# A change to a kernel

A Trainium2 kernel in raw Bass. Each change is traced through the code before it is run; then its result is given, and at the end why.

## The inputs

From the reference program:

~~~python
D_MODEL = 1024
BATCH = 1
SEQ = 256
DEPTH = 1
EPS = 1e-6
CHUNK = 128
SSD_INNER = D_MODEL
SSD_HEADDIM = 64
SSD_HEADS = SSD_INNER // SSD_HEADDIM
SSD_GROUPS = 2
SSD_STATE = 128
SSD_CONV = 4
SSD_CONV_DIM = SSD_INNER + 2 * SSD_GROUPS * SSD_STATE
LRU_WIDTH = D_MODEL
LRU_BLOCKS = 4
LRU_BLOCK = LRU_WIDTH // LRU_BLOCKS
LRU_CONV = 4
LRU_C = 8.0
RET_HEADS = 4
RET_QK_DIM = D_MODEL // (2 * RET_HEADS)
RET_V_DIM = D_MODEL // RET_HEADS
RET_WIDTH = RET_HEADS * RET_V_DIM
ROPE_BASE = 10000.0
FFN_DIM = 3 * D_MODEL
FFN_CONV = 3
N_BRANCHES = 3
IN_SPLITS = (SSD_INNER, SSD_CONV_DIM, SSD_HEADS, LRU_WIDTH, LRU_WIDTH,
             RET_HEADS * RET_QK_DIM, RET_HEADS * RET_QK_DIM, RET_WIDTH, RET_WIDTH,
             N_BRANCHES * D_MODEL)
IN_PROJ_DIM = sum(IN_SPLITS)
DEPTH_2 = 2
CTX_LEN = 256
GRID_W = 64
CONV_W = D_MODEL // 4
CONV_K = 31
MLSTM_DH = 64
MLSTM_W = D_MODEL // 4
MLSTM_HEADS = MLSTM_W // MLSTM_DH
MLSTM_CHUNK = 64
DIFF_DH = 64
Q_BLOCK = 128
def setup_inputs(seed=0):
    out = dict(first_inputs(seed))
    for name, value in second_inputs(seed + 1).items():
        if name != "x":
            out[name + "_2"] = value
    return out
def setup_inputs(seed=0):
    import zlib
    import numpy as np
    out = dict(_drawn_inputs(seed))
    spreads = {}
    factors = {'ssd_conv_b': 3.247,
     'ssd_norm': 4.365,
     'lru_b_a': 8.0,
     'lru_b_i': 8.0,
     'norm_ffn': 3.254,
     'ffn_conv_b': 4.229,
     'norm1_g_2': 5.349,
     'norm2_g_2': 4.538,
     'conv_b_2': 7.593,
     'conv_ln_g_2': 8.0,
     'conv_ln_b_2': 8.0,
     'mlstm_norm_g_2': 8.0,
     'diff_norm_g_2': 7.104,
     'final_g_2': 2.966}
    for name, (base, spread) in spreads.items():
        noise = np.random.default_rng([zlib.crc32(name.encode()), seed]).standard_normal(out[name].shape)
        drawn = base * np.exp(spread * noise) if base else spread * noise
        out[name] = jnp.asarray(drawn.astype(out[name].dtype))
    for name, factor in factors.items():
        out[name] = (out[name] * factor).astype(out[name].dtype)
    return out
~~~

## The kernel

This version passes the check below. Parts that the changes do not touch are left out, as marked.

~~~python
import math
from contextlib import ExitStack
import numpy as np
# ... lines 4 to 9 stand in the diff
AX = mybir.AxisListType
P = 128
D = 1024
KT = D // P
T = 256
# ... lines 15 to 20 stand in the diff
RET_H = 4
LRU_O = 8
ML_H, ML_D = 4, 64
DF_H = 4
CONV_K = 31
PEER_H, TOPK, NK = 8, 16, 128
# ... lines 27 to 29 left out
    at = 0
# ... lines 31 to 44 left out
SMALL, N_SMALL = small_columns()
# ... lines 46 to 57 stand in the diff
def shape_tables():
# ... lines 59 to 64 stand in the diff
    i = np.arange(P)
    put(c, CONST, "ident", np.eye(P, dtype=f))
    put(c, CONST, "iota", np.tile(i.astype(f), (P, 1)))
# ... lines 68 to 82 stand in the diff
        sel[h, h] = 1.0
# ... lines 84 to 96 left out
    n = np.arange(T)
# ... lines 98 to 104 stand in the diff
    def take(self, *shape):
# ... lines 106 to 114 left out
def linker(eng, sem):
    n = [0]
    def link(ins):
        n[0] += 1
# ... lines 119 to 137 stand in the diff
        blocks_done = ctx.enter_context(nc.semaphore("blocks_done"))
        def cc(name):
            o, n = CONST[name]
            return CS[:, o:o + n]
# ... lines 142 to 147 stand in the diff
        order += [(w_lru, i) for i in range(4)]
# ... lines 149 to 182 left out
        def arrived(pe, n, it=None):
            value = 16 * (n // NS + 1)
            pe.wait_ge(w_ready[n % NS], value if it is None else it * 16 + value)
        def col(n, kt, width=P):
            return ring[:, n % NS, kt * width:(kt + 1) * width]
        def product(pe, n, out_ap, rhs, it=None):
            arrived(pe, n, it)
            for kt in range(KT):
                mm = pe.matmul(out_ap, col(n, kt), rhs(kt), start=(kt == 0), stop=(kt == KT - 1))
            mm.then_inc(blocks_done, 1)
# ... lines 193 to 208 left out
        def rms_phase(jobs, count=0):
            with Phase("squares", "sums", "inverse", "roots", "v_chain", "normed") as (
# ... lines 211 to 215 left out
                def _(sp):
                    stream(sp, count)
# ... lines 218 to 236 left out
                def _(dve):
                    link = linker(dve, v_chain)
                    for j, (src, dst, gain, shift) in enumerate(jobs):
# ... lines 240 to 246 left out
                        if shift is not None:
                            dve.wait_ge(normed, KT * (j + 1))
# ... lines 249 to 260 stand in the diff
            def _(sp):
                sp.dma_start(CS[:, :], consts).then_inc(loaded, 16)
                sp.dma_start(SM[:, :], smalls).then_inc(loaded, 16)
                sp.dma_start(X[:, :, :, :], x).then_inc(loaded, 16)
                stream(sp, 0)
                sp.wait_ge(loaded, 48)
            @block.vector
            def _(dve):
                dve.memset(ones[:, :], 1.0)
        def xl(kt):
            return X[:, kt, 1, :]
        def hl(kt):
            return H[:, kt, 1, :]
# ... lines 274 to 281 stand in the diff
            return TB[:, o:o + n]
        xbc = A.take(12, T)
        xl_conv = A.take(8, T)
# ... lines 285 to 303 left out
        n0 = used[0]
        with Phase("tables_in", "by_act", "by_dve", "dt_sum", "a_chain", "v_chain", "dt_soft", "dt_read") as (
                block, tables_in, by_act, by_dve, dt_sum, a_chain, v_chain, dt_soft, dt_read):
            sems = {"act": by_act, "dve": by_dve}
# ... lines 308 to 315 stand in the diff
                    mm = pe.matmul(bank[4][0:SSD_H, 0:T], sm("w_dt")[:, kt * SSD_H:(kt + 1) * SSD_H], hl(kt),
# ... lines 317 to 345 left out
            def _(act):
# ... lines 347 to 352 left out
                for b in range(20, 84):
                    f, dst, i = kinds[b]
                    if b == 36:
                        for c in range(12):
                            act.wait_ge(by_dve, c + 1)
                            act.activation(xbc[:, c, :], xbc[:, c, :], ACT.Silu)
# ... lines 359 to 366 stand in the diff
        seg = A.take(2, 384)
# ... lines 368 to 370 left out
        with Phase("small_t", "xs_t", "cb_ps", "bc_ps", "y_ps", "yt_ps", "v_small", "v_xs", "v_cb", "v_seg",
# ... lines 372 to 375 left out
            def _(sp):
                stream(sp, 0)
# ... lines 378 to 431 left out
            def _(dve):
# ... lines 433 to 438 left out
                for t in range(TT):
                    dve.wait_ge(xs_t, t + 1)
                    for c in range(2):
                        dve.tensor_tensor(
                            xs_tok[:, t, c * 512:(c + 1) * 512].rearrange("p (h e) -> p h e", e=SSD_P),
                            bank[2 * t + c][:, :].rearrange("p (h e) -> p h e", e=SSD_P),
                            dt_tok[:, t, c * 8:(c + 1) * 8].unsqueeze(2).to_broadcast([P, 8, SSD_P]),
# ... lines 446 to 452 stand in the diff
                    if h >= 2:
# ... lines 454 to 459 left out
                for h in range(SSD_H):
# ... lines 461 to 463 left out
                    dve.tensor_tensor(seg[:, h % 2, :], seg[:, h % 2, :], cb[:, h // 8, :], ALU.mult).then_inc(v_m, 1)
# ... lines 465 to 469 left out
                dve.tensor_tensor(xbc[:, 0:8, :], xbc[:, 0:8, :], z_gate, ALU.mult)
# ... lines 471 to 478 stand in the diff
        sp_l = A.take(3, 8)
        n0 = used[0]
        with Phase("v_c", "a_lam", "v_r", "a_r", "a_sp", "v_sp", "gates_ps", "a_gates", "a_exp", "v_u2",
# ... lines 482 to 486 left out
            def _(sp):
                stream(sp, 4)
# ... lines 489 to 533 left out
            def _(dve):
# ... lines 535 to 548 left out
                for o in range(LRU_O):
# ... lines 550 to 553 left out
# ... lines 554 to 561 stand in the diff
        sc = A.take(2, 384)
        y_ret = A.take(8, T)
        ysq = A.take(2, 2, T)
        rs_r = A.take(RET_H, T)
        with Phase("rot_ps", "v_rot", "rotated", "vt_ps", "a_vt", "sc_ps", "v_sc", "y_ps", "a_y", "a_sq", "norm_ps",
# ... lines 567 to 571 left out
            def _(sp):
                stream(sp, 0)
            @block.tensor
            def _(pe):
# ... lines 576 to 582 stand in the diff
# ... lines 583 to 633 left out
            def _(dve):
# ... lines 635 to 651 left out
                for h in range(RET_H):
                    dve.wait_ge(a_root, h + 1)
# ... lines 654 to 661 stand in the diff
# ... lines 662 to 664 left out
            def _(sp):
                stream(sp, 24)
            @block.tensor
            def _(pe):
                for b in range(24):
                    evac_wait(pe, {"dve": by_dve}, ["dve"] * 24, b, 4)
                    product(pe, n0 + b, bank[b % 4][:, 0:T], lambda kt: branches[b // 8][:, kt, :])
# ... lines 672 to 685 left out
        def residual(n, rhs, gain=None, streams=(1,), kgroups=1):
# ... lines 687 to 689 left out
            with Phase("by_dve") as (block, by_dve):
                @block.sync
                def _(sp):
                    stream(sp, n * kgroups)
# ... lines 694 to 706 left out
                def _(dve):
                    for d in range(n):
                        dve.wait_ge(blocks_done, n0 + (d + 1) * kgroups)
                        for j, s in enumerate(streams):
                            ps = bank[d % 4][:, j * T:(j + 1) * T]
                            if gain is None:
                                dve.tensor_tensor(X[:, d, s, :], X[:, d, s, :], ps, ALU.add).then_inc(by_dve, 1)
                            else:
                                dve.scalar_tensor_tensor(X[:, d, s, :], ps, gain(d, s), X[:, d, s, :], ALU.mult,
# ... lines 716 to 723 stand in the diff
        n0 = used[0]
        with Phase("v_conv", "a_gelu", "by_dve", "v_chain") as (block, v_conv, a_gelu, by_dve, v_chain):
            @block.sync
            def _(sp):
                stream(sp, 48)
            @block.tensor
            def _(pe):
                for b in range(48):
                    if b >= 6:
                        pe.wait_ge(by_dve if b % 2 else v_conv, (b - 6) // 2 + 1)
                    product(pe, n0 + b, bank[b % 6][:, 0:T], hl)
            @block.scalar
            def _(act):
                for i in range(FFN_T):
                    act.wait_ge(v_conv, i + 1)
                    act.activation(f[:, i, :], f[:, i, :], ACT.Gelu_apprx_tanh).then_inc(a_gelu, 1)
# ... lines 740 to 742 left out
                def up(i):
                    dve.wait_ge(a_gelu, i + 1)
                    dve.wait_ge(blocks_done, n0 + 2 * i + 2)
                    dve.tensor_tensor(f[:, i, :], f[:, i, :], bank[(2 * i + 1) % 6][:, 0:T], ALU.mult).then_inc(by_dve, 1)
# ... lines 747 to 760 left out
# ... lines 761 to 768 stand in the diff
            streams = (1,) if last else (0, 1)
# ... lines 770 to 782 left out
                def _(sp):
                    stream(sp, 48)
                @block.scalar
                def _(act):
                    act.activation(cond.rearrange("p a b -> p (a b)"), sm("cond"), ACT.Silu).then_inc(a_cond, 1)
                    act.wait_ge(v_lam, 1)
                    act.activation(lam2, lam2, ACT.Exp).then_inc(a_lam, 1)
                @block.tensor
                def _(pe):
                    pe.wait_ge(a_cond, 1)
                    with pe.Fori(0, 48 // NS) as it:
                        for u in range(NS):
                            product(pe, n0 + u, bank[0][:, bass.ds(it * (2 * NS) + 2 * u, 2)], lambda kt: cond[:, kt, :], it)
# ... lines 796 to 812 left out
            def norm_jobs(gain, first, ss):
# ... lines 814 to 821 stand in the diff
# ... lines 822 to 828 left out
            kinds += [(ACT.Copy, m, i) for m in (mq, mk, mv) for i in range(2)]
# ... lines 830 to 839 stand in the diff
                @block.tensor
                def _(pe):
                    for b in range(25):
                        evac_wait(pe, {"act": by_act, "dve": by_dve}, evac, b, 6)
                        product(pe, n0 + b, bank[b % 6][:, :], lambda kt: H[:, kt, :, :].rearrange("p s t -> p (s t)"))
# ... lines 845 to 872 left out
                def _(sp):
                    stream(sp, 0)
# ... lines 875 to 945 left out
            with Phase("zeroed", "a_soft", "v_lf", "v_state", "a_en", "tok_ps", "v_tok", "vt_ps", "v_vt", "bc_ps",
# ... lines 947 to 951 left out
                def _(sp):
                    stream(sp, 0)
                @block.gpsimd
                def _(pool):
                    pool.memset(Bt, 0.0)
                    pool.memset(Mx, 0.0)
                    pool.memset(v_aug, 1.0)
                    pool.memset(on, 1.0).then_inc(zeroed, 1)
# ... lines 960 to 979 left out
                def _(pe):
# ... lines 981 to 995 left out
                    for h in range(ML_H):
                        r = slice((h % 2) * 64, (h % 2) * 64 + 64)
# ... lines 998 to 1004 stand in the diff
                                      start=True, stop=True).then_inc(sc_ps, 1)
                        for d in range(2):
                            if h:
                                pe.wait_ge(v_h, 2 * (h - 1) + d + 1)
                            pe.wait_ge(v_w, 8 * h + 4 * (d + 1))
# ... lines 1010 to 1022 left out
                def _(dve):
# ... lines 1024 to 1047 left out
                    for h in range(ML_H):
# ... lines 1049 to 1058 left out
                        for d in range(2):
                            for st in range(4):
# ... lines 1061 to 1064 left out
                                for lo, hi in spans(d, st):
                                    w = dve.tensor_tensor(wb[:, d, st, lo:hi], wb[:, d, st, lo:hi],
                                                          bank[2 + st][:, lo:hi], ALU.mult)
# ... lines 1068 to 1074 stand in the diff
                            a, nt = tiles[0], len(tiles)
# ... lines 1076 to 1102 left out
                    for b in range(2):
# ... lines 1104 to 1111 stand in the diff
            E = A.take(2, 2, 2 * T)
# ... lines 1113 to 1118 left out
            with Phase("rot_ps", "v_rot", "rotated", "vt_ps", "a_vt", "sc_ps", "v_max", "a_exp", "v_p", "pt_ps",
# ... lines 1120 to 1126 left out
                def _(sp):
                    sp.dma_start(ax_t.rearrange("p a b -> p (a b)"), axial).then_inc(rotated, 16)
                    stream(sp, 0)
                @block.tensor
                def _(pe):
# ... lines 1132 to 1138 stand in the diff
                        for tt in range(4):
# ... lines 1140 to 1206 left out
                def _(dve):
# ... lines 1208 to 1244 left out
                    for h in range(DF_H):
                        dve.wait_ge(norm_ps, h + 1)
                        link(dve.tensor_scalar(drs[:, h % 2, t0:], bank[h % 2][:, t0:], 1.0 / P, EPS, ALU.mult, ALU.add))
                        dve.reciprocal(drs[:, h % 2, t0:], drs[:, h % 2, t0:]).then_inc(v_inv, 1)
# ... lines 1249 to 1260 stand in the diff
            peer_mark = A.at
# ... lines 1262 to 1266 left out
                def _(sp):
                    sp.dma_start(KK.rearrange("p a b -> p (a b)"), keys2[l]).then_inc(keys_in, 16)
                    stream(sp, 8)
                    sp.wait_ge(keys_in, 16)
# ... lines 1271 to 1278 left out
                def _(act):
                    for b in range(8):
                        act.wait_ge(blocks_done, n0 + b + 1)
                        act.activation(qT[:, b, t0:], bank[b % 4][:, t0:], ACT.Copy).then_inc(by_act, 1)
# ... lines 1283 to 1293 left out
            half = A.take(2, PEER_H, TOPK)
# ... lines 1295 to 1305 stand in the diff
                        tt = route[n]
                        if n:
                            pe.wait_ge(a_s, 4 * n)
# ... lines 1309 to 1342 left out
                def _(dve):
# ... lines 1344 to 1358 left out
                    for n, tt in enumerate(route):
# ... lines 1360 to 1384 left out
                        dve.tensor_tensor(top, top, zsum[:, 1, :].unsqueeze(2).to_broadcast([P, PEER_H, TOPK]),
                                          ALU.subtract).then_inc(v_diff, 1)
                        dve.wait_ge(a_e, n + 1)
                        link(dve.tensor_reduce(zsum[:, 0, :], top, AX.X, ALU.add))
                        link(dve.reciprocal(zsum[:, 0, :], zsum[:, 0, :]))
# ... lines 1390 to 1407 stand in the diff
                            dve.tensor_scalar(hotA[:, u, :], cc("iota"), rows_[:, bass.ds(t, 1)], wts[:, bass.ds(t, 1)],
                                              ALU.is_equal, ALU.mult)
                            dve.tensor_scalar(hotB[:, u, :], cc("iota"), cols_[:, bass.ds(t, 1)], None,
                                              ALU.is_equal).then_inc(v_hot, 1)
# ... lines 1412 to 1418 left out
                    def _(pe):
# ... lines 1420 to 1429 left out
                        with pe.Fori(1, T // 16) as it:
                            for g in range(4):
                                group = lambda t, g=g: it * 4 + g
# ... lines 1433 to 1500 stand in the diff
                        for c in range(2):
                            for t in range(TT):
                                act.activation(y_tok[:, t, c * 512:(c + 1) * 512], bank[2 * t + c][:, :],
                                               ACT.Copy).then_inc(a_y, 1)
                    @block.tensor
                    def _(pe):
                        for b in range(8):
# ... lines 1508 to 1512 left out
                            mm.then_inc(t_ps, 1)
                    @block.vector
                    def _(dve):
                        for b in range(8):
# ... lines 1517 to 1524 stand in the diff
            @block.sync
            def _(sp):
                sp.dma_start(out, H[:, :, 1, :]).then_inc(stored, 16)
                sp.wait_ge(stored, 16)
# ... lines 1529 to 1535 left out
def lay_out(i):
    z = np.zeros
    sm = z((P, N_SMALL), np.float32)
    def put(name, a):
        o, n = SMALL[name]
        sm[:a.shape[0], o:o + n] = a.reshape(a.shape[0], n)
# ... lines 1542 to 1566 left out
    lru = [i[n][0].reshape(4, 2, P, 2, P).transpose(2, 0, 3, 1, 4).reshape(P, 2, D).transpose(1, 0, 2)
           for n in ("lru_w_a", "lru_w_i")]
# ... lines 1569 to 1602 left out
        uv = np.empty((2 * NK, P, D), np.float32)
        uv[0] = U[0]
# ... lines 1605 to 1608 left out
# ... lines 1609 to 1632 stand in the diff
~~~

## The check

Each version is built for the chip and then run in the instruction-level simulator with its race detector on. The run must end, and the outputs must be finite and agree with the reference within bounds. A version can fail by a data race, a semaphore race, a deadlock, NaN or inf, wrong values, a read of memory that it has not written, or a refusal by the build. The simulator fills memory that was never written with NaN and refuses most reads of bytes that still belong to an earlier tile.

## Change 1, to the kernel above

~~~diff
--- before.py
+++ after.py
@@ -4,6 +4,7 @@
 import concourse.bass as bass
 from concourse import mybir
 F32 = mybir.dt.float32
+F32R = mybir.dt.float32r
 U32 = mybir.dt.uint32
 ALU = mybir.AluOpType
 ACT = mybir.ActivationFunctionType
@@ -15,6 +16,7 @@
 TT = T // P
 EPS = 1e-6
 NS = 4
+NH = 3
 SLOT = D
 FFN_T = 3 * D // P
 SSD_H, SSD_P = 16, 64
@@ -46,12 +48,13 @@
 def const_columns():
     cols = {}
     at = 0
-    for name, n in (("ident", P), ("iota", P), ("rot", P), ("causal", 384), ("anti", P), ("selm", ML_H * P),
-                    ("iota16", 16)):
+    for name, n in (("ident", P), ("iota", P), ("iota16", 16)):
         cols[name] = (at, n)
         at += n
     return cols, at
 CONST, N_CONST = const_columns()
+MIX = {"rot": (0, P), "causal": (P, 384), "anti": (512, P), "selm": (640, ML_H * P)}
+N_MIX = 640 + ML_H * P
 TABLE = {"sel": (0, SSD_H * P), "ret_cos": (2048, T), "ret_sin": (2304, T), "retk_cos": (2560, T),
          "retk_sin": (2816, T), "ret_mask": (3072, RET_H * 384)}
 N_TABLE = 3072 + RET_H * 384
@@ -59,6 +62,7 @@
     f = np.float32
     c = np.zeros((P, N_CONST), f)
     t = np.zeros((P, N_TABLE), f)
+    m = np.zeros((P, N_MIX), f)
     def put(a, cols, name, v):
         o, n = cols[name]
         a[:v.shape[0], o:o + n] = v.reshape(v.shape[0], n)
@@ -68,15 +72,15 @@
     rot = np.zeros((P, P), f)
     rot[i[1::2], i[0::2]] = -1.0
     rot[i[0::2], i[1::2]] = 1.0
-    put(c, CONST, "rot", rot)
+    put(m, MIX, "rot", rot)
     tri = (i[None, :] >= i[:, None]).astype(f)
-    put(c, CONST, "causal", np.concatenate([tri, np.ones((P, P), f), tri], 1))
-    put(c, CONST, "anti", (i[None, :] <= i[:, None]).astype(f))
+    put(m, MIX, "causal", np.concatenate([tri, np.ones((P, P), f), tri], 1))
+    put(m, MIX, "anti", (i[None, :] <= i[:, None]).astype(f))
     selm = np.zeros((36, ML_H, P), f)
     for r in range(ML_H):
         selm[r, r] = 1.0
         selm[32 + r, r] = 1.0
-    put(c, CONST, "selm", selm)
+    put(m, MIX, "selm", selm)
     put(c, CONST, "iota16", np.tile(np.arange(16, dtype=f), (P, 1)))
     sel = np.zeros((SSD_H, SSD_H, P), f)
     for h in range(SSD_H):
@@ -98,7 +102,7 @@
     inv = (10000.0 ** (-np.arange(0, 32, 2, dtype=f) / f(32))).astype(f)
     ang = np.concatenate([(n // 64).astype(f)[:, None] * inv, (n % 64).astype(f)[:, None] * inv], -1).T
     rope = np.stack([np.tile(np.repeat(np.cos(ang), 2, 0), (2, 1)), np.tile(np.repeat(np.sin(ang), 2, 0), (2, 1))], 1)
-    return {"consts": c, "tables": t, "axial": rope.astype(f).reshape(P, 2 * T)}
+    return {"consts": c, "mix_tables": m, "tables": t, "axial": rope.astype(f).reshape(P, 2 * T)}
 class Space:
     def __init__(self, tensor, size):
         self.tensor, self.size, self.at = tensor, size, 0
@@ -119,19 +123,25 @@
         ins.then_inc(sem, 1)
         eng.wait_ge(sem, n[0])
     return link
-def build(nc, x, smalls, consts, tables, axial, w_in1, w_lru, w_br, w_o1, w_f1, w_f2, ada, w_in2,
-          w_out2, w_q2, keys2, uv, out, dump=None, stop=None):
+def build(nc, x, smalls, consts, mix_tables, tables, axial, w_in1, w_lru, w_br, w_o1, w_f1, w_f2, ada, w_in2,
+          w_out2, w_q2, keys2, uv, out):
     ctx = ExitStack()
     with ctx:
         def sb(name, shape):
             return ctx.enter_context(nc.sbuf_tensor(name, shape, F32))
-        ring = sb("ring", [P, NS, SLOT])
+        def pair_of(name, shape):
+            at = (nc.sbuf_base + 31) // 32 * 32
+            return sb(name, shape), nc.alloc_sbuf_tensor_at(name + "_r", shape, F32R, offset=at)
+        ring, ring_lo = pair_of("ring", [P, NS, SLOT])
+        ring_hi = ctx.enter_context(nc.sbuf_tensor("ring_hi", [P, NH, SLOT], F32R))
         X = sb("X", [P, KT, 2, T])
-        H = sb("H", [P, KT, 2, T])
+        H, H_r = pair_of("H", [P, KT, 2, T])
+        spill = nc.dram_tensor("spill", (P, KT, T), F32, kind="Internal").ap()
         CS = sb("CS", [P, N_CONST])
         SM = sb("SM", [P, N_SMALL])
         ones = sb("ones", [P, P])
-        n_arena = 38000
+        n_arena = 36248
+        arena_at = (nc.sbuf_base + 31) // 32 * 32
         arena = sb("arena", [P, n_arena])
         bank = [ctx.enter_context(nc.psum_tensor(f"bank{i}", [P, 512], F32)) for i in range(8)]
         w_ready = [ctx.enter_context(nc.semaphore(f"w_ready{i}")) for i in range(NS)]
@@ -142,6 +152,9 @@
         def sm(name):
             o, n = SMALL[name]
             return SM[:, o:o + n]
+        def mx(name):
+            o, n = MIX[name]
+            return MT[:, o:o + n]
         ident = cc("ident")
         order = []
         order += [(w_in1, i) for i in range(84)]
@@ -249,12 +262,6 @@
                             for kt in range(KT):
                                 dve.tensor_scalar(dst(kt), dst(kt), shift(kt), None, ALU.add)
                 A.at = mark
-        def finish(src, width):
-            with Phase("dumped") as (block, dumped):
-                @block.sync
-                def _(sp):
-                    sp.dma_start(dump[:, 0:width], src).then_inc(dumped, 16)
-                    sp.wait_ge(dumped, 16)
         A = Space(arena, n_arena)
         with Phase("loaded") as (block, loaded):
             @block.sync
@@ -274,8 +281,7 @@
         def column(name, first=0):
             return lambda kt: sm(name)[:, first + kt:first + kt + 1]
         rms_phase([(xl, hl, column("norm_mix"), None)])
-        if stop == "rms":
-            return finish(H[:, :, 1, :], 2048)
+        MT = A.take(N_MIX)
         TB = A.take(N_TABLE)
         def table(name):
             o, n = TABLE[name]
@@ -308,8 +314,9 @@
             @block.sync
             def _(sp):
                 sp.dma_start(TB, tables).then_inc(tables_in, 16)
+                sp.dma_start(MT, mix_tables).then_inc(tables_in, 16)
                 stream(sp, 84)
-                sp.wait_ge(tables_in, 16)
+                sp.wait_ge(tables_in, 32)
             @block.tensor
             def _(pe):
                 for kt in range(KT):
@@ -359,8 +366,6 @@
                     act.wait_ge(blocks_done, n0 + b + 1)
                     act.activation(dst[:, i, :], bank[b % 4][:, 0:T], f).then_inc(by_act, 1)
         used[0] += 84
-        if stop == "proj":
-            return finish(xbc, 3072)
         A.at = mixer_mark
         xs_tok = A.take(TT, D)
         cb = A.take(2, 384)
@@ -446,7 +451,7 @@
                             ALU.mult).then_inc(v_xs, 1)
                 for g in range(2):
                     dve.wait_ge(cb_ps, g + 1)
-                    dve.tensor_tensor(cb[:, g, :], bank[5 + g][:, 0:384], cc("causal"), ALU.mult).then_inc(v_cb, 1)
+                    dve.tensor_tensor(cb[:, g, :], bank[5 + g][:, 0:384], mx("causal"), ALU.mult).then_inc(v_cb, 1)
                 dve.wait_ge(v_cb, 2)
                 def segment(h):
                     dve.wait_ge(bc_ps, h + 1)
@@ -471,8 +476,6 @@
         y_ssd = xbc
         A.at = mixer_mark
         rms_phase([(lambda kt: xbc[:, kt, :], lambda kt: xbc[:, kt, :], column("ssd_norm"), None)])
-        if stop == "ssd":
-            return finish(xbc[:, 0:8, :], 2048)
         A.at = mixer_mark
         r_g = A.take(8, T)
         i_g = A.take(8, T)
@@ -554,8 +557,6 @@
                     dve.tensor_tensor(xl_conv[:, o, :], u, y_gate[:, o, :], ALU.mult)
         used[0] += 4
         y_lru = xl_conv
-        if stop == "lru":
-            return finish(xl_conv, 2048)
         A.at = mixer_mark
         v_tok = A.take(TT, D)
         tmp = A.take(2, T)
@@ -576,7 +577,7 @@
                 for n, (q, _) in enumerate(qk):
                     if n >= 2:
                         pe.wait_ge(v_rot, n - 1)
-                    pe.matmul(bank[n % 2][:, 0:T], cc("rot"), q, start=True, stop=True).then_inc(rot_ps, 1)
+                    pe.matmul(bank[n % 2][:, 0:T], mx("rot"), q, start=True, stop=True).then_inc(rot_ps, 1)
                 for b in range(8):
                     if b >= 2:
                         pe.wait_ge(a_vt, b - 1)
@@ -654,8 +655,6 @@
                     y = y_ret[:, 2 * h:2 * h + 2, :]
                     link(dve.tensor_tensor(y, y, rs_r[:, h, :].unsqueeze(1).to_broadcast([P, 2, T]), ALU.mult))
                     dve.tensor_tensor(y, y, g_gate[:, 2 * h:2 * h + 2, :], ALU.mult)
-        if stop == "ret":
-            return finish(y_ret, 2048)
         merged = z_gate
         n0 = used[0]
         with Phase("by_dve", "v_chain") as (block, by_dve, v_chain):
@@ -716,8 +715,6 @@
                                                          ALU.add).then_inc(by_dve, 1)
             used[0] += n * kgroups
         residual(8, lambda kt: merged[:, kt, :])
-        if stop == "mix":
-            return finish(X[:, :, 1, :], 2048)
         A.at = 0
         rms_phase([(xl, hl, column("norm_ffn"), None)])
         f = A.take(FFN_T, T)
@@ -761,8 +758,6 @@
         residual(8, lambda kt: f[:, kt, :], kgroups=3)
         A.at = 0
         rms_phase([(xl, xl, column("norm_final"), None)])
-        if stop == "block1":
-            return finish(X[:, :, 1, :], 2048)
         for l in range(LAYERS):
             last = l == LAYERS - 1
             lam_init = 0.8 - 0.6 * math.exp(-0.3 * l)
@@ -814,8 +809,7 @@
                 return [((lambda kt, s=s: X[:, kt, s, :]), (lambda kt, s=s: H[:, kt, s, :]),
                          (lambda kt, s=s: gain[:, kt, s:s + 1]), (lambda kt, s=s: mod[:, first + kt, s:s + 1])) for s in ss]
             rms_phase(norm_jobs(gain1, 0, (0, 1)))
-            if stop == f"norm{l}":
-                return finish(H[:, :, :, :], 4096)
+            MT = A.take(N_MIX)
             mix = A.take(8, 2 * T)
             mix_mark = A.at
             u_pad = A.take(2, 2, T + CONV_K - 1)
@@ -830,10 +824,12 @@
             kinds += [(ACT.Copy, m, i) for m in (dq, dk, dv) for i in range(4)]
             evac = ["dve" if isinstance(k[0], str) else "act" for k in kinds]
             n0 = used[0]
-            with Phase("by_act", "by_dve", "padded", "v_gate") as (block, by_act, by_dve, padded, v_gate):
+            with Phase("by_act", "by_dve", "padded", "tables_in") as (block, by_act, by_dve, padded, tables_in):
                 @block.sync
                 def _(sp):
+                    sp.dma_start(MT, mix_tables).then_inc(tables_in, 16)
                     stream(sp, 25)
+                    sp.wait_ge(tables_in, 16)
                 @block.gpsimd
                 def _(pool):
                     pool.memset(u_pad, 0.0).then_inc(padded, 1)
@@ -998,7 +994,7 @@
                         if h:
                             pe.wait_ge(v_w, 8 * h)
                         for d in range(2):
-                            pe.matmul(bank[d][:, t0:], cc("selm")[32 * d:32 * d + 4, h * P:(h + 1) * P],
+                            pe.matmul(bank[d][:, t0:], mx("selm")[32 * d:32 * d + 4, h * P:(h + 1) * P],
                                       Mx[32 * d:32 * d + 4, t0:], start=True, stop=True).then_inc(bc_ps, 1)
                         for st in range(4):
                             pe.matmul(bank[2 + st][:, t0:], mk[r, h // 2, st * P:(st + 1) * P], mq[r, h // 2, t0:],
@@ -1068,7 +1064,7 @@
                                 if diag:
                                     link(w)
                                     w = dve.tensor_tensor(wb[:, d, st, st * P:(st + 1) * P], wb[:, d, st, st * P:(st + 1) * P],
-                                                          cc("anti") if d else cc("causal")[:, 0:P], ALU.mult)
+                                                          mx("anti") if d else mx("causal")[:, 0:P], ALU.mult)
                                 w.then_inc(v_w, 1)
                         for d in range(2):
                             c = 32 * d + h
@@ -1104,8 +1100,6 @@
                         dve.wait_ge(ht_ps, b + 1)
                         dve.scalar_tensor_tensor(mix[:, 2 + b, t0:], bank[b][:, t0:], sm(f"ml_norm{l}"), mo[:, b, t0:],
                                                  ALU.mult, ALU.mult)
-            if stop == f"ml{l}":
-                return finish(mix, 4096)
             A.at = conv_mark
             dv_tok = A.take(4, 4 * P)
             tmp = A.take(2, T)
@@ -1132,7 +1126,7 @@
                     for n, q in enumerate(qk):
                         if n >= 2:
                             pe.wait_ge(v_rot, n - 1)
-                        pe.matmul(bank[n % 2][:, 0:T], cc("rot"), q, start=True, stop=True).then_inc(rot_ps, 1)
+                        pe.matmul(bank[n % 2][:, 0:T], mx("rot"), q, start=True, stop=True).then_inc(rot_ps, 1)
                     for b in range(4):
                         if b >= 2:
                             pe.wait_ge(a_vt, b - 1)
@@ -1249,12 +1243,8 @@
                         dve.wait_ge(a_root, h + 1)
                         dve.scalar_tensor_tensor(mix[:, 4 + h, t0:], yd[:, h, t0:], dg, drs[:, h % 2, t0:],
                                                  ALU.mult, ALU.mult)
-            if stop == f"mixers{l}":
-                return finish(mix, 4096)
             A.at = mix_mark
             residual(8, lambda kt: mix[:, kt, t0:], gain=lambda d, s: mod[:, 16 + d, s:s + 1], streams=streams)
-            if stop == f"mix{l}":
-                return finish(X[:, :, :, :], 4096)
             A.at = layer_mark
             rms_phase(norm_jobs(gain2, 24, streams))
             R = [A.take(3, T) for _ in streams]
@@ -1295,11 +1285,14 @@
             found = A.take(3, PEER_H * TOPK)
             zsum = A.take(2, PEER_H)
             route = tiles
-            with Phase("s_ps", "a_s", "v_read", "v_diff", "a_e", "v_found", "t_ps", "a_t", "v_chain") as (
-                    block, s_ps, a_s, v_read, v_diff, a_e, v_found, t_ps, a_t, v_chain):
+            with Phase("s_ps", "a_s", "v_read", "v_diff", "a_e", "v_found", "t_ps", "a_t", "v_chain", "spilled") as (
+                    block, s_ps, a_s, v_read, v_diff, a_e, v_found, t_ps, a_t, v_chain, spilled):
                 @block.sync
                 def _(sp):
                     stream(sp, 0)
+                    if not last:
+                        sp.dma_start(spill, H[:, :, 1, :]).then_inc(spilled, 16)
+                        sp.wait_ge(spilled, 16)
                 @block.tensor
                 def _(pe):
                     def scores(n):
@@ -1390,18 +1383,22 @@
                         dve.tensor_tensor(found[:, 2, :].rearrange("p (h k) -> p h k", k=TOPK), top,
                                           zsum[:, 0, :].unsqueeze(2).to_broadcast([P, PEER_H, TOPK]),
                                           ALU.mult).then_inc(v_found, 1)
-            if stop == f"route{l}":
-                return finish(arena[:, 160:160 + 4096], 4096)
             for j, s in enumerate(streams):
                 A.at = peer_mark
                 G = A.take(NK, T)
                 hotA = A.take(4, P)
                 hotB = A.take(4, P)
                 rows_, cols_, wts = (R[j][:, i, :] for i in range(3))
-                with Phase("v_hot", "g_ps", "a_g") as (block, v_hot, g_ps, a_g):
+                with Phase("v_hot", "g_ps", "a_g", "x_hi") as (block, v_hot, g_ps, a_g, x_hi):
                     @block.sync
                     def _(sp):
                         stream(sp, 0)
+                    @block.gpsimd
+                    def _(pool):
+                        for kt in range(KT):
+                            pool.wait_ge(x_hi, kt + 1)
+                            pool.tensor_tensor(H_r[:, kt, s, :], H[:, kt, s, :], H_r[:, kt, 1 - s, :].bitcast(F32),
+                                               ALU.subtract)
                     @block.vector
                     def _(dve):
                         def one_hots(t, u):
@@ -1433,68 +1430,128 @@
                                 products(it * 16 + 4 * g, g)
                     @block.scalar
                     def _(act):
+                        for kt in range(KT):
+                            act.activation(H_r[:, kt, 1 - s, :], H[:, kt, s, :], ACT.Copy).then_inc(x_hi, 1)
                         with act.Fori(0, T // 16) as it:
                             for g in range(4):
                                 act.wait_ge(g_ps, it * 16 + (4 * g + 4))
                                 act.activation(G[:, :, bass.ds(it * 16 + 4 * g, 4)].rearrange("p j t -> p t j"),
                                                bank[g][:, :].rearrange("p (t j) -> p t j", t=4), ACT.Copy).then_inc(a_g, 1)
                 A.at = peer_mark + NK * T
-                act_w = A.take(4, T)
+                A.at = (A.at + 7) // 8 * 8
+                parts = nc.alloc_sbuf_tensor_at(f"w_parts{l}{s}", [P, 4, T], F32R, offset=arena_at + 4 * A.at)
+                W = A.take(4, T)[:, 0:2, :]
+                W_lo, W_hi = parts[:, 0:2, :], parts[:, 2:4, :]
+                x_hi_, x_lo_ = H_r[:, :, 1 - s, :], H_r[:, :, s, :]
                 n0 = used[0]
-                with Phase("a_gelu", "v_w") as (block, a_gelu, v_w):
+                pairs = NK - 2
+                with Phase("a_hi", "v_lo", "a_gelu", "v_prod", "v_whi", "v_w") as (
+                        block, a_hi, v_lo, a_gelu, v_prod, v_whi, v_w):
                     @block.sync
                     def _(sp):
                         stream(sp, 2 * NK)
+                    @block.scalar
+                    def _(act):
+                        def high(m, turn=0):
+                            arrived(act, n0 + m, turn * 3)
+                            if m >= NH:
+                                act.wait_ge(blocks_done, turn * 12 + (n0 + m - NH + 1))
+                            act.activation(ring_hi[:, m % NH, :], ring[:, (n0 + m) % NS, :], ACT.Copy).then_inc(a_hi, 1)
+                        def gelu(c, turn=0):
+                            act.wait_ge(blocks_done, turn * 12 + (n0 + max(2 * c, 1)))
+                            act.activation(W[:, c % 2, :], bank[4 + c % 2][:, 0:T], ACT.Gelu).then_inc(a_gelu, 1)
+                        for m in range(NH):
+                            high(m)
+                        gelu(0)
+                        high(3)
+                        high(4)
+                        with act.Fori(0, pairs // 6 - 1) as turn:
+                            for c in range(1, 7):
+                                gelu(c, turn)
+                                high(2 * c + 3, turn)
+                                high(2 * c + 4, turn)
+                        for c in range(NK - 7, NK):
+                            gelu(c)
+                            for m in (2 * c + 3, 2 * c + 4):
+                                if m < 2 * NK:
+                                    high(m)
+                    @block.vector
+                    def _(dve):
+                        def low(m, turn=0):
+                            dve.wait_ge(a_hi, turn * 12 + (m + 1))
+                            slot = (n0 + m) % NS
+                            dve.tensor_tensor(ring_lo[:, slot, :], ring[:, slot, :], ring_hi[:, m % NH, :].bitcast(F32),
+                                              ALU.subtract).then_inc(v_lo, 1)
+                        def weigh(c, turn=0):
+                            w, g = W[:, c % 2, :], G[:, bass.ds(turn * 6 + c, 1), :].rearrange("p a t -> p (a t)")
+                            dve.wait_ge(a_gelu, turn * 6 + (c + 1))
+                            dve.tensor_tensor(w, w, g, ALU.mult).then_inc(v_prod, 1)
+                            dve.wait_ge(v_prod, turn * 6 + (c + 1))
+                            dve.tensor_copy(W_hi[:, c % 2, :], w).then_inc(v_whi, 1)
+                            dve.wait_ge(v_whi, turn * 6 + (c + 1))
+                            dve.tensor_tensor(W_lo[:, c % 2, :], w, W_hi[:, c % 2, :].bitcast(F32),
+                                              ALU.subtract).then_inc(v_w, 1)
+                        for m in range(NH):
+                            low(m)
+                        weigh(0)
+                        low(3)
+                        low(4)
+                        with dve.Fori(0, pairs // 6 - 1) as turn:
+                            for c in range(1, 7):
+                                weigh(c, turn)
+                                low(2 * c + 3, turn)
+                                low(2 * c + 4, turn)
+                        for c in range(NK - 7, NK):
+                            weigh(c)
+                            for m in (2 * c + 3, 2 * c + 4):
+                                if m < 2 * NK:
+                                    low(m)
                     @block.tensor
                     def _(pe):
-                        def up(n, b, it=None):
-                            product(pe, n, bank[4 + b][:, 0:T], lambda kt: H[:, kt, s, :], it)
-                        def down(n, b, it=None, start=False, stop=False):
-                            arrived(pe, n, it)
+                        def up(c, turn=0):
+                            m = max(2 * c - 1, 0)
+                            pe.wait_ge(v_lo, turn * 12 + (m + 1))
+                            if c >= 2:
+                                pe.wait_ge(a_gelu, turn * 6 + (c - 1))
+                            hi, lo, o = ring_hi[:, m % NH, :], ring_lo[:, (n0 + m) % NS, :], bank[4 + c % 2][:, 0:T]
+                            for kt in range(KT):
+                                k = slice(kt * P, (kt + 1) * P)
+                                pe.matmul(o, hi[:, k], x_hi_[:, kt, :], start=(kt == 0), stop=False)
+                                pe.matmul(o, hi[:, k], x_lo_[:, kt, :], start=False, stop=False)
+                                mm = pe.matmul(o, lo[:, k], x_hi_[:, kt, :], start=False, stop=(kt == KT - 1))
+                            mm.then_inc(blocks_done, 1)
+                        def down(c, turn=0, start=False, stop=False):
+                            m = 2 * c + 2 if c < NK - 1 else 2 * NK - 1
+                            pe.wait_ge(v_lo, turn * 12 + (m + 1))
+                            pe.wait_ge(v_w, turn * 6 + (c + 1))
+                            hi, lo = ring_hi[:, m % NH, :], ring_lo[:, (n0 + m) % NS, :]
+                            halves = [(e, slice(e * 512, (e + 1) * 512)) for e in range(2)]
                             for t in range(TT):
-                                for c in range(2):
-                                    mm = pe.matmul(bank[2 * t + c][:, :], act_w[:, b, t * P:(t + 1) * P],
-                                                   ring[:, n % NS, c * 512:(c + 1) * 512], start=start, stop=stop)
+                                w_hi, w_lo = (w[:, c % 2, t * P:(t + 1) * P] for w in (W_hi, W_lo))
+                                for e, v in halves:
+                                    pe.matmul(bank[2 * t + e][:, :], w_hi, hi[:, v], start=start, stop=False)
+                                for e, v in halves:
+                                    pe.matmul(bank[2 * t + e][:, :], w_hi, lo[:, v], start=False, stop=False)
+                                for e, v in halves:
+                                    mm = pe.matmul(bank[2 * t + e][:, :], w_lo, hi[:, v], start=False, stop=stop)
                             mm.then_inc(blocks_done, 1)
-                        up(n0, 0)
-                        for c in range(3):
-                            up(n0 + 1 + 2 * c, c + 1)
-                            pe.wait_ge(v_w, c + 1)
-                            down(n0 + 2 + 2 * c, c, start=(c == 0))
-                        with pe.Fori(0, (NK - 4) // 4) as i4:
-                            for u in range(4):
-                                pe.wait_ge(a_gelu, i4 * 4 + (u + 1))
-                                n = n0 + 7 + 2 * u
-                                up(n, (4 + u) % 4, i4 * 2)
-                                pe.wait_ge(v_w, i4 * 4 + (u + 4))
-                                down(n + 1, (3 + u) % 4, i4 * 2)
-                        pe.wait_ge(v_w, NK)
-                        down(n0 + 2 * NK - 1, 3, stop=True)
-                    @block.scalar
-                    def _(act):
-                        def gelu(b, done):
-                            act.wait_ge(blocks_done, done)
-                            act.activation(act_w[:, b, :], bank[4 + b][:, 0:T], ACT.Gelu).then_inc(a_gelu, 1)
-                        gelu(0, n0 + 1)
-                        for c in range(1, 4):
-                            gelu(c, n0 + 2 * c)
-                        with act.Fori(1, NK // 4) as i4:
-                            for u in range(4):
-                                gelu(u, i4 * 8 + (n0 + 2 * u))
-                    @block.vector
-                    def _(dve):
-                        with dve.Fori(0, NK // 4) as i4:
-                            for u in range(4):
-                                dve.wait_ge(a_gelu, i4 * 4 + (u + 1))
-                                dve.tensor_tensor(act_w[:, u, :], act_w[:, u, :],
-                                                  G[:, bass.ds(i4 * 4 + u, 1), :].rearrange("p a t -> p (a t)"),
-                                                  ALU.mult).then_inc(v_w, 1)
+                        up(0)
+                        up(1)
+                        down(0, start=True)
+                        with pe.Fori(0, pairs // 6) as turn:
+                            for c in range(1, 7):
+                                up(c + 1, turn)
+                                down(c, turn)
+                        down(NK - 1, stop=True)
                 used[0] += 2 * NK
                 A.at = peer_mark
                 y_tok = A.take(TT, D)
-                with Phase("a_y", "t_ps", "v_x") as (block, a_y, t_ps, v_x):
+                with Phase("a_y", "t_ps", "v_x", "back") as (block, a_y, t_ps, v_x, back):
                     @block.sync
                     def _(sp):
+                        if s == 0:
+                            sp.dma_start(H[:, :, 1, :], spill).then_inc(back, 16)
+                            sp.wait_ge(back, 16)
                         stream(sp, 0)
                     @block.scalar
                     def _(act):
@@ -1517,8 +1574,6 @@
                             dve.wait_ge(t_ps, b + 1)
                             dve.scalar_tensor_tensor(X[:, b, s, :], bank[4 + b % 4][:, 0:T], mod[:, 40 + b, s:s + 1],
                                                      X[:, b, s, :], ALU.mult, ALU.add).then_inc(v_x, 1)
-            if stop == f"layer{l}":
-                return finish(X[:, :, :, :], 4096)
         A.at = 0
         rms_phase([(xl, hl, column("final_g"), None)])
         with Phase("stored") as (block, stored):
@@ -1609,24 +1664,17 @@
     d["smalls"] = sm
     d.update(shape_tables())
     return d
-def launch(i, stop=None):
+def kernel(**inputs):
     import concourse.bacc as bacc
     from concourse.bass_utils import run_bass_kernel_spmd
     nc = bacc.Bacc("TRN2", target_bir_lowering=False, num_devices=1)
-    arrays = lay_out(i)
+    arrays = lay_out({n: np.asarray(a) for n, a in inputs.items()})
     ap = {name: nc.dram_tensor("in_" + name, a.shape, mybir.dt.from_np(a.dtype), kind="ExternalInput").ap()
           for name, a in arrays.items()}
     out = nc.dram_tensor("out_0", (P, KT, T), F32, kind="ExternalOutput").ap()
-    extra = {}
-    if stop:
-        extra = dict(stop=stop, dump=nc.dram_tensor("dump", (P, 4096), F32, kind="ExternalOutput").ap())
     pair = lambda n: [ap[f"{n}{l}"] for l in range(LAYERS)]
-    build(nc, ap["x"], ap["smalls"], ap["consts"], ap["tables"], ap["axial"], ap["w_in1"], ap["w_lru"], ap["w_br"],
+    build(nc, ap["x"], ap["smalls"], ap["consts"], ap["mix_tables"], ap["tables"], ap["axial"], ap["w_in1"], ap["w_lru"], ap["w_br"],
           ap["w_o1"], ap["w_f1"], ap["w_f2"], pair("ada"), pair("w_in2_"), pair("w_out2_"), pair("w_q2_"),
-          pair("keys2_"), pair("uv"), out, **extra)
+          pair("keys2_"), pair("uv"), out)
     r = run_bass_kernel_spmd(nc, [{"in_" + n: a for n, a in arrays.items()}], core_ids=[0])
-    if stop:
-        return r.results[0]["dump"]
     return r.results[0]["out_0"].transpose(2, 1, 0).reshape(1, T, D)
-def kernel(**inputs):
-    return launch({n: np.asarray(a) for n, a in inputs.items()})
~~~

### Trace

1. Hunks in order.
- Constants: `F32R`, `NH = 3`; rot, causal, anti, selm move from `CONST` to `MIX` (1152 columns), new input `mix_tables`.
- `build`: `pair_of` lays an F32R alias over `ring` (`ring_lo`) and `H` (`H_r`); new `ring_hi` [P, 3, 1024]; DRAM `spill`; `n_arena` 36248; `arena_at`.
- `mx` reads `MT`; `finish` and all `stop` returns removed.
- `MT = A.take(N_MIX)` in block 1 and per layer, loaded on `tables_in`; `v_gate` dropped from a Phase list; five `cc` reads become `mx`.
- Route phase: `H[:, :, 1, :]` goes to `spill` on `spilled`.
- One-hot phase: ScalarE writes the high part of x, GpSimd the low part, semaphore `x_hi`.
- Expert phase rewritten: banks 0-5, `a_hi`, `v_lo`, `a_gelu`, `v_prod`, `v_whi`, `v_w`, `blocks_done`.
- Transpose phase restores `H` on `back`; launcher merged.

2. SBUF, against a kernel that fits. `ring_hi` adds 3·1024·4 = 12288 B. `CS` loses 1152·4 = 4608 B. The arena loses 1752·4 = 7008 B. Net growth is 672 B plus alignment. `N_SMALL` is left out, so the total cannot be formed.

3. Arena in the expert phase. `MT` is taken after the first `rms_phase` of the layer; `A.at = layer_mark` precedes `R`, so with the mark set before `MT` it is released. From the removed dump `arena[:, 160:160 + 4096]` the layer's base is about 160. Two streams: `R` = 2·768 = 1536, `peer_mark` ≈ 1696, `G` = 32768 gives 34464, `W`/`parts` 1024 gives about 35490, under 36248. The mixer peaks, now 1152 higher against a limit 1752 lower, are in lines left out.

4. Is `MT` written before each read? Block 1: both DMAs increment `tables_in`, and SP ends on `sp.wait_ge(tables_in, 32)`, the full count of both. The printed readers (`mx("causal")`, `mx("rot")`) are in later phases. `MT` is taken before `TB` and `xbc`, so below `mixer_mark`. In the layer it is taken before `mix_mark` and reloaded under `sp.wait_ge(tables_in, 16)`. A left-out wait on `tables_in` 16 inside the block-1 phase would be ambiguous; no printed line has one. Uses of `v_gate` would lie in lines 845 to 872, left out.

5. Splitting x. For s = 0: ScalarE writes `H_r[:, kt, 1, :]`, the bytes of stream 1's input. The route phase saved them, ending on `sp.wait_ge(spilled, 16)`. GpSimd waits `x_hi` kt+1, then overwrites `H[:, kt, 0, :]` in place with the remainder, after ScalarE's read of the same kt completed. The restore runs under `if s == 0` and `sp.wait_ge(back, 16)`, a phase before s = 1 reads. For s = 1 the high part lands in stream 0's half, whose expert pass is over. In the last layer streams = (1,), no spill, and the final `rms_phase` rewrites `hl`. All GpSimd operands are SBUF and each kt is disjoint from its neighbour.

6. Loop counts. pairs = 126; TensorE runs 21 turns, c = 1..126 effective, `up` to 127, then `down(127)`. ScalarE and VectorE run 20 turns, c = 1..120, then `range(121, 128)`. `high` covers m = 0..4, then 5..244, then 245..255 (c = 126 gives 255, 256 is skipped): 256 increments. A turn advances m by 12, divisible by NS = 4 and NH = 3, and c by 6, even, so static slots stay right.

7. Block order. up(0) m = 0, up(1) m = 1, down(0) m = 2, up(2) m = 3, down(1) m = 4, last up(127) m = 253, down(126) m = 254, down(127) m = 255. The old code had the same sequence (n0, n0+1, n0+2, … n0+255), and block m raises `blocks_done` to n0+m+1.

8. `arrived(act, n0 + m, turn * 3)`: twelve blocks add three uses per slot, 48 counts; `it * 16 + value` gives turn·48. For m = 5, turn 1 (block 17): 16·((n0+5)//4+1)+48 = 16·((n0+17)//4+1). With turn = 0, `it` is 0 and the value is unchanged. The counts agree.

9. Ring slot life. DMA writes, `high` reads, `low` waits `a_hi` m+1 and overwrites in place, TensorE waits `v_lo` m+1. `stream` is left out; the printed consumers free slots only through `blocks_done`, and block m's increment sits on its last matmul, which follows `low(m)` and `high(m)` by those waits. Can `ring_hi[m % 3]` be rewritten early? `high(m)` waits `blocks_done` n0+m−2, block m−3 finished, and that block waited `v_lo` m−2, covering VectorE's read too.

10. Banks 4, 5. `gelu(c)` waits n0+max(2c, 1): up(c) is block 2c−1, count n0+2c; up(0) gives n0+1. Does up(c) overwrite a bank still being read? It waits `a_gelu` c−1, gelu(c−2) done. In the loop c+1 ≥ 2 statically, so the wait is always emitted: turn 3, up(2) is c = 20, value 19.

11. `parts` overlays the four taken rows: `W_lo` = rows 0-1, the same bytes as `W`; `W_hi` = rows 2-3. `weigh` chains its three VectorE instructions through `v_prod` and `v_whi`, as the Trainium skill's page "VectorE: DVE Perf Modes" requires for a same-engine read after write. Can gelu(c) overwrite `W[c % 2]` while down(c−2) reads it as `W_lo`? down(c−2) is block 2c−2, count n0+2c−1, below gelu's wait n0+2c; the page "TensorE: Matmul & The Clock Gate" states matmuls complete in program order. For c = 2: down(0) is count n0+3, the wait is n0+4. `W_hi` is rewritten behind `a_gelu` c+1, which inherits that order.

12. Deadlock? ScalarE order: high 0-2, gelu(0), high(3), high(4), gelu(1), high(5), high(6). high(3) needs block 0, high(4) block 1; up(1) needs only `v_lo` 2. down(0) needs `v_lo` 3 and weigh(0), both early. up(2) needs low(3), gelu(0). high(5) needs block 2, high(6) block 3, down(1) needs low(4) and weigh(1), which precede low(5). Generally high(2c+4) needs up(c+1), which needs low(2c+1) from the previous step. The arrival of block m needs slot m−4 freed, earlier than high's own wait on m−3. No cycle forms.

13. Values and operand types. Each product is hi·hi + hi·lo + lo·hi; only lo·lo is dropped. If the copy rounds nothing, lo is 0 and only hi·hi is left. `start` is set once per bank: kt = 0 for `up`, the first pair of down(0) for banks 0-3. Both matmul operands are F32R tensors written as F32R by an engine; DMA writes only the F32 names, avoiding the casting rule in the page "DMA: Bandwidth & Descriptors". How the build and simulator treat aliased tensors and a GpSimd float32r output, the Trainium skill does not say.

14. Weighing. No printed line shows a race, cycle or unwritten read. The riskiest new access is gelu(c) writing bytes that down(c−2) reads as `W_lo`, closed by `act.wait_ge(blocks_done, turn * 12 + (n0 + max(2 * c, 1)))`. The remaining risk is a build refusal over space, float32r or aliases, undecided by the printed lines. The forecast is a pass.

Verdict before the run: it passes the check (chance of passing: 62 in 100).

### Result

The version passed the check.

## Why change 1 passed

A near version read memory that it had not written, or went out of bounds:

~~~text
RuntimeError: Attempt to read data for sbuf tensor H (id: 10) accessed memory that's potentially conflicting with
  - H_r_50 (line 134, 
~~~

From that version to this one (the hunks that bear on the fault; 15 others are left out):

~~~diff
--- before.py
+++ after.py
@@ -1428,5 +1398,6 @@
                         for kt in range(KT):
                             pool.wait_ge(x_hi, kt + 1)
-                            pool.tensor_tensor(H_r[:, kt, s, :], H[:, kt, s, :], H[:, kt, 1 - s, :], ALU.subtract)
+                            pool.tensor_tensor(H_r[:, kt, s, :], H[:, kt, s, :], H_r[:, kt, 1 - s, :].bitcast(F32),
+                                               ALU.subtract)
                     @block.vector
                     def _(dve):
~~~

`pair_of` gives the same bytes two names, `H` and `H_r`. The weak place is the one-hot phase. ScalarE writes the high part through `H_r[:, kt, 1 - s, :]`, and GpSimd then subtracts it.

The deciding rule comes from the message: the simulator refuses most reads under one tensor's name of bytes last written under another's. The near version read the high part as `H[:, kt, 1 - s, :]`. Its message names that pair of tensors: a read of `H` conflicting with `H_r_50`. The printed part names no instruction, but the operand changed in the hunk above is such a read: the name `H` on bytes that ScalarE had just written as `H_r`. The other 15 hunks are not printed.

This version reads `H_r[:, kt, 1 - s, :].bitcast(F32)`, the writer's name, behind `pool.wait_ge(x_hi, kt + 1)`. The other input, `H[:, kt, s, :]`, was last written as `H`: by `rms_phase`, or for s = 1 after s = 0 by `sp.dma_start(H[:, :, 1, :], spill)`.

The expert phase keeps the same rule. `low` reads `ring` as the DMA wrote it, and TensorE reads `ring_lo`. `gelu` writes `W` under the arena name before `weigh` reads it, and `W_hi` and `W_lo` are read through `parts`.

The near version had the same `x_hi` wait and addressed the same bytes, so on a chip it would likely compute the same values (not run).

The trace in hindsight. One count is false: step 1 says five `cc` reads become `mx`, but the diff changes six on five lines (`mx("anti")` and `mx("causal")` share one). Steps 9 to 12 closed the ordering risks. Step 5 checked the order and the bytes of the GpSimd subtraction, but never the name under which it reads the high part, which is the line the near version broke. Step 13 left aliasing open although the check states the rule, and step 14 ranked `gelu` against `down` as the riskiest access instead.

The result settles, for the build and simulator only, the space, the aliases and the GpSimd float32r output. Step 3 guessed `layer_mark` and the base of about 160; steps 4 and 9 rested on left-out lines (`mixer_mark`, `v_gate`, `stream`).

To carry over. When a change lays a second SBUF tensor over an existing one, list every read of those bytes and check that it uses the name of the last writer, with `.bitcast` where the type differs. A correct semaphore wait does not satisfy the simulator's ownership check.
